# A change to a kernel

A Trainium2 kernel in raw Bass. Each change is traced through the code before it is run; then its result is given, and at the end why.

## The inputs

From the reference program:

~~~python
D_MODEL = 2048
BATCH = 1
SEQ = 512
DEPTH = 1
DEC_BATCH = 1
DEC_SEQ = 32
PAST_LEN = 256
CHUNK = 64
N_META = 16
MIX_WIDTH = D_MODEL
HEAD_DIM = 128
ATTN_WIDTH = MIX_WIDTH // 2
CONV_WIDTH = MIX_WIDTH - ATTN_WIDTH
N_HEADS = ATTN_WIDTH // HEAD_DIM
CONV_GROUP = 128
CONV_K = 3
D_FF = ((8 * D_MODEL // 3 + 255) // 256) * 256
IN_WIDTH = 3 * ATTN_WIDTH + 3 * CONV_WIDTH
SPLITS = [ATTN_WIDTH, 2 * ATTN_WIDTH, 3 * ATTN_WIDTH, 3 * ATTN_WIDTH + CONV_WIDTH, 3 * ATTN_WIDTH + 2 * CONV_WIDTH]
Q_BLOCK = 128
EPS = 1e-6
SB_SCALE = HEAD_DIM ** -0.5
kernel_name = "hymba_stickbreak_shortconv_stream_step"
_drawn_inputs = setup_inputs
def setup_inputs(seed: int = 0) -> dict:
    key = jax.random.key(seed)
    ks = jax.random.split(key, 20)
    f32 = jnp.float32
    def nrm(k, shape, scale):
        return jax.random.normal(k, shape, f32) * scale
    def gain(k, shape):
        return 1.0 + 0.05 * jax.random.normal(k, shape, f32)
    return {
        "x_prompt": nrm(ks[0], (BATCH, SEQ, D_MODEL), 1.0),
        "x_sample": nrm(ks[1], (DEC_BATCH, DEC_SEQ, D_MODEL), 1.0),
        "cache_k": nrm(ks[2], (DEPTH, DEC_BATCH, PAST_LEN, N_HEADS, HEAD_DIM), 1.0),
        "cache_v": nrm(ks[3], (DEPTH, DEC_BATCH, PAST_LEN, N_HEADS, HEAD_DIM), 1.0),
        "state_conv": nrm(ks[4], (DEPTH, DEC_BATCH, CONV_K - 1, CONV_WIDTH), 1.0),
        "meta": nrm(ks[5], (N_META, D_MODEL), 1.0),
        "w_in": nrm(ks[6], (DEPTH, D_MODEL, IN_WIDTH), D_MODEL ** -0.5),
        "w_out": nrm(ks[7], (DEPTH, MIX_WIDTH, D_MODEL), MIX_WIDTH ** -0.5),
        "conv_w": nrm(ks[8], (DEPTH, CONV_K, CONV_WIDTH), CONV_K ** -0.5),
        "g_pre_mix": gain(ks[9], (DEPTH, D_MODEL)),
        "g_post_mix": gain(ks[10], (DEPTH, D_MODEL)),
        "g_attn_out": gain(ks[11], (DEPTH, ATTN_WIDTH)),
        "g_conv_out": gain(ks[12], (DEPTH, CONV_WIDTH)),
        "g_pre_ffn": gain(ks[13], (DEPTH, D_MODEL)),
        "g_post_ffn": gain(ks[14], (DEPTH, D_MODEL)),
        "w_gate": nrm(ks[15], (DEPTH, D_MODEL, D_FF), D_MODEL ** -0.5),
        "w_up": nrm(ks[16], (DEPTH, D_MODEL, D_FF), D_MODEL ** -0.5),
        "w_down": nrm(ks[17], (DEPTH, D_FF, D_MODEL), D_FF ** -0.5),
    }
def setup_inputs(seed=0):
    import zlib
    import numpy as np
    out = dict(_drawn_inputs(seed))
    spreads = {}
    factors = {}
    for name, (base, spread) in spreads.items():
        noise = np.random.default_rng([zlib.crc32(name.encode()), seed]).standard_normal(out[name].shape)
        drawn = base * np.exp(spread * noise) if base else spread * noise
        out[name] = __import__('jax').numpy.asarray(drawn.astype(out[name].dtype))
    for name, factor in factors.items():
        out[name] = (out[name] * factor).astype(out[name].dtype)
    return out
~~~

## The kernel

This version passes the check below. Parts that the changes do not touch are left out, as marked.

~~~python
from contextlib import ExitStack
import concourse.bass as bass
from concourse import mybir
F32 = mybir.dt.float32
F32R = mybir.dt.float32r
ALU = mybir.AluOpType
ACT = mybir.ActivationFunctionType
P = 128
EPS = 1e-6
def build_layer(nc, x_prompt, x_sample, cache_k, cache_v, state_conv, meta, w_in, w_out, conv_w,
                g_pre_mix, g_post_mix, g_attn_out, g_conv_out, g_pre_ffn, g_post_ffn,
                w_gate, w_up, w_down,
                y_prompt, y_sample, new_k_prompt, new_v_prompt, new_conv_prompt,
                new_k_sample, new_v_sample, new_conv_sample, h_scratch):
    D = x_prompt.shape[2]
    SEQ = x_prompt.shape[1]
    NMETA = meta.shape[0]
    TP = NMETA + SEQ
    TS = x_sample.shape[1]
    T = TP + TS
    HALF = T // 2
    LATE = slice(NMETA, T)
    LHALF = (T - NMETA) // 2
    KC = D // P
    HEADS = cache_k.shape[3]
    GROUPS = conv_w.shape[2] // P
# ... lines 27 to 30 left out
    QB = MAIN // P
    SCALE = float(P) ** -0.5
    assert ((T - NMETA) % 4, QB, TAIL, TS, PAST, HEADS, GROUPS) == (0, 4, 16, 32, 2 * P, 8, 8)
# ... lines 34 to 45 stand in the diff
    T_FF = IN_T + OUT_T
    KH = KC // 2
    TH = (T - NMETA) // 2
# ... lines 49 to 61 left out
    BANK = 512
# ... lines 63 to 65 left out
    ZW = B3 + queries_of[3]
# ... lines 67 to 77 left out
    with ExitStack() as ctx:
        slab = ctx.enter_context(nc.sbuf_tensor("slab", [P, 212736 // 4], F32))
        slab_at = nc.sbuf_base - 212736
        def sb_at(name, at, shape, dt=F32):
            return nc.alloc_sbuf_tensor_at(name, shape, dt, offset=slab_at + at)
        def sem(name):
            return ctx.enter_context(nc.semaphore(name))
# ... lines 85 to 95 left out
        rstd = sb_at("rstd", 208896, [P, T])
        buf_g = sb_at("buf_g", 114816, [P, T])
# ... lines 98 to 110 left out
        at = 0
        qkv_f, at = carve(at, 3 * T)
        bT, at = carve(at, T)
        cT, at = carve(at, T)
        vtok_f, at = carve(at, 6 * P)
        ktok_f, at = carve(at, 6 * P)
        soft, at = carve(at, ZW)
        relu, at = carve(at, ZW)
        kc_tok_f, at = carve(at, 2 * P)
        kcT, at = carve(at, 2 * P)
        vc_f, at = carve(at, 2 * P)
        uext, at = carve(at, TP + TS + 4)
        ulast_f, at = carve(at, 4 * GROUPS)
        assert at <= KC * T
        qkv = qkv_f.rearrange("p (c t) -> p c t", c=3)
        vT, kT, qT = (qkv[:, c, :] for c in range(3))
        y_conv = sb_at("y_conv", 112640, [P, T - NMETA])
        vtok = vtok_f.rearrange("p (j d) -> p j d", j=6)
        ktok = ktok_f.rearrange("p (j d) -> p j d", j=6)
        kc_tok = kc_tok_f.rearrange("p (j d) -> p j d", j=2)
        vc = vc_f.rearrange("p (j d) -> p j d", j=2)
# ... lines 132 to 169 left out
        y_sq_sum = sb_at("y_sq_sum", 87040 + 2 * TL * 4, [P, TL])
        def y_of(c):
# ... lines 172 to 178 stand in the diff
        x_tok = [wide[:, j * D:(j + 1) * D] for j in range(QB)] + [misc[:, 0:D]]
        H_NEAR = 12
        end = D + H_NEAR * T
        h_near = misc[:, D:end].rearrange("p (s t) -> p s t", s=H_NEAR)
        h_more = sb_at("h_more", 120832, [P, KC - H_NEAR, T])
        col_rows = wide[0:NCOL, QB * D:QB * D + P]
        assert end <= KC * T
# ... lines 186 to 194 left out
        ps = ctx.enter_context(nc.psum_tensor("ps", [P, 8, 512], F32))
# ... lines 196 to 200 left out
        bank_a, bank_b, bank_c, bank_d = (ps[:, 4 + j, :] for j in range(4))
# ... lines 202 to 228 left out
        in_done = sem("in_done")
        in_copied = sem("in_copied")
        in_added = sem("in_added")
        in_stored = [sem(f"in_stored{j}") for j in range(2)]
# ... lines 233 to 235 left out
        hi_ready = sem("hi_ready")
        lo_ready = sem("lo_ready")
        first_used = sem("first_used")
        chunk_done = sem("chunk_done")
        chunk_copied = sem("chunk_copied")
        kc_loaded = sem("kc_loaded")
        vc_loaded = sem("vc_loaded")
        kc_turned = sem("kc_turned")
        kc_copied = sem("kc_copied")
        v_turned = sem("v_turned")
        v_copied = sem("v_copied")
        k_turned = sem("k_turned")
        k_copied = sem("k_copied")
        ends_turned = sem("ends_turned")
        ends_copied = sem("ends_copied")
        k_stored = sem("k_stored")
        v_stored = sem("v_stored")
        qkv_loaded = sem("qkv_loaded")
        qkv_scaled = sem("qkv_scaled")
        z_ready = sem("z_ready")
        abs_ready = sem("abs_ready")
# ... lines 257 to 263 left out
        w_made = sem("w_made")
        w_ready = sem("w_ready")
        o_ready = sem("o_ready")
        o_copied = sem("o_copied")
# ... lines 268 to 270 left out
        norm_summed = sem("norm_summed")
        norm_log = sem("norm_log")
# ... lines 273 to 278 stand in the diff
        ulast_turned = sem("ulast_turned")
        ulast_copied = sem("ulast_copied")
# ... lines 281 to 351 left out
        block = ctx.enter_context(nc.Block())
        WIDER = 8
        def out_tile(phase, k):
            return 4 * phase[1] + k if phase[0] == 4 else -1
        def raw_slot(phase, k):
            if phase[0] == FRONT_T:
                return in_raw[:, k % 4, :]
            if out_tile(phase, k) == 4 * KC + 5:
                return last_early[:, :]
            if out_tile(phase, k) == 4 * KC + 4:
                return t2_raw[:, :, :].rearrange("p k n -> p (k n)")
            if out_tile(phase, k) >= WIDER and k % 4 >= 2:
                return raw_more[:, (k % 2) * TK * P:(k % 2 + 1) * TK * P]
            return w_raw[:, (k % 2) * TK * P:(k % 2 + 1) * TK * P]
        def raw_loaded(phase, k):
            o = out_tile(phase, k)
            if o >= WIDER:
                in_place = (o - WIDER) // 4 + 1
                if k % 4 >= 2:
                    return out_loaded[k % 2], 16 * in_place
                return w_loaded[k % 2], 16 * (loads_of((4, WIDER // 4, T_OUT), k % 2 - 2) - FRONT_T // 2 + in_place)
            if phase[0] == FRONT_T:
                return in_loaded[k % 4], 16 * (k // 4 + 1)
            return w_loaded[k % 2], 16 * (loads_of(phase, k) - FRONT_T // 2)
        def in_arrived(j, b):
            return in_loaded[b], 16 * (FRONT_T // 4 + j + 1)
        SUMS_STEP = (SQUARES + 2) // 3
        assert SUMS_STEP + 1 < IN_STEPS
# ... lines 380 to 382 left out
        def last_in_slot(slot):
            return max(i for i in range(7 * IN_STEPS - SLOTS, 7 * IN_STEPS) if i % SLOTS == slot)
# ... lines 385 to 398 left out
        def out_quarter(j, t, n):
            return in_out[:, (j + FRONT // 2) % 2, n, t * HALF:(t + 1) * HALF]
        def in_copies(j, q):
# ... lines 402 to 408 stand in the diff
            return 2 * c + 1 if c < HEADS else 2 * (c - HEADS) + 2
        def round_weights(phase, k):
            t = tile_no(phase, k)
            nc.scalar.wait_ge(*raw_loaded(phase, k))
            if FRONT_T <= t < FRONT_T + SLOTS:
                nc.scalar.wait_ge(in_done, last_in_slot(t % SLOTS) + 1)
            elif out_tile(phase, k) >= 4 * KC + SLOTS:
                nc.scalar.wait_ge(product_done, k - SLOTS + 1)
            elif not known(t) or t >= SLOTS:
                nc.scalar.wait_ge(*tile_used(phase, k - SLOTS))
            nc.scalar.copy(w_hi[:, k % SLOTS, :], raw_slot(phase, k)).then_inc(hi_ready, 1)
        def rest_of_weights(phase, k, engine=nc.vector):
            t = tile_no(phase, k)
            engine.wait_ge(hi_ready, t + 1)
            engine.tensor_tensor(w_lo[:, k % SLOTS, :], raw_slot(phase, k),
                                 w_hi[:, k % SLOTS, :].bitcast(F32), ALU.subtract).then_inc(lo_ready, 1)
        def multiply(slot, nk, width, col, x_hi, x_lo, x_at, out, ks, first, last):
# ... lines 426 to 429 left out
            for k in ks:
                for w, x, begins, ends in ((hi, x_hi, first and k == 0, False), (hi, x_lo, False, False),
                                           (lo, x_hi, False, last and k == nk - 1)):
                    for h in range(2):
                        mm = nc.tensor.matmul(out[:, h, :], w[:, k, col:col + width],
# ... lines 435 to 507 left out
        AW = HEADS * P
# ... lines 509 to 513 left out
        def _(sp):
# ... lines 515 to 524 left out
            def load(phase, k, src):
# ... lines 526 to 532 left out
                elif o >= WIDER + 2:
                    sp.wait_ge(norm_summed, HEADS + GROUPS)
                elif t < FRONT_T:
# ... lines 536 to 539 left out
                dst = raw_slot(phase, k).rearrange("p (k n) -> p k n", k=src.shape[-2])
                sp.dma_start(dst, src).then_inc(raw_loaded(phase, k)[0], 16)
# ... lines 542 to 549 stand in the diff
            def load_first(k):
                c, half = k // 2, k % 2
                at_col = HEAD_COLS[c // 2] + c % 2 * P
                load(phase0, k, w_in_v[:, TK * half:TK * (half + 1), at_col:at_col + P])
# ... lines 554 to 566 left out
            def load_in_tile(j, b):
                if j:
                    sp.wait_ge(in_lo, 7 * (j - 1) + {IN_B11: T1, IN_B12: T3, IN_B21: T4, IN_B22: B22}[b] + 1)
                else:
# ... lines 571 to 577 stand in the diff
            load_first(0)
            load_x(1)
# ... lines 580 to 598 left out
            sp.wait_ge(in_lo, 7 * (IN_STEPS - 1) + T1 + 1)
            for p in range(GROUPS // 2):
                load_groups(p)
            def load_out(q):
                at_col = q % (KC // 2) * 2 * P
# ... lines 604 to 608 left out
            sp.wait_ge(mixed, HEADS + GROUPS)
            sp.wait_ge(conv_stored, 32)
            sp.wait_ge(k_stored, 48 * HEADS)
            sp.wait_ge(v_stored, 48 * HEADS)
# ... lines 613 to 665 left out
        def _(pe):
# ... lines 667 to 686 left out
            def turn(out, src, n):
                return nc.tensor.transpose(out, src, ident[0:n, 0:n])
            pe.wait_ge(const_ready, 4)
            for c in range(KC + 3):
                if c < KC:
# ... lines 692 to 701 left out
                    mm.then_inc(x_turned, 1)
                if c == 1:
                    pe.wait_ge(cols_loaded, 16 * 8)
                    turn(bank_d[:, 0:NCOL], col_rows, NCOL).then_inc(cols_turned, 1)
                if c >= 3:
                    k = c - 3
                    if k % TK == 0:
                        pe.wait_ge(lo_ready, k // TK + 1)
                    pe.wait_ge(x_ready, k + 1)
                    mm = multiply(k // TK, TK, P, 0, act_hi, act_lo, k // TK * TK, acc[0], [k % TK],
                                  k < TK, k >= TK)
                    if k % TK == TK - 1:
                        mm.then_inc((first_used, chunk_done)[k // TK], 1)
            pe.wait_ge(h_left, KC)
            pe.wait_ge(h_right, KC)
            def input_sums():
                pe.wait_ge(diag_ready, 1)
                for j in range(QB + 1):
                    n = P if j < QB else TAIL + TS
                    mm = nc.tensor.matmul((bank_a, bank_b)[j // 4][:, j % 4 * P:j % 4 * P + n], neg1[0:n, :],
                                          diag[0:n, j * P:j * P + n], start=j % 4 == 0, stop=True,
                                          skip_group_check=True)
                mm.then_inc(ms_ready, 1)
            def row_sums(added_up, made, total, square):
                pe.wait_ge(added_up, KC - 1)
                for part, x in enumerate((total, square)):
                    if part:
                        pe.wait_ge(made, KC)
                    for h, bank in enumerate((bank_a, bank_b)):
                        mm = nc.tensor.matmul(bank[:, 0:LHALF], neg1[:, :], x[:, h * LHALF:(h + 1) * LHALF],
                                              start=part == 0, stop=part == 1)
                mm.then_inc(ms_ready, 1)
            def into(out, w, x, start=False):
                return nc.tensor.matmul(out, w, x, start=start, stop=True, skip_group_check=True)
            def scores(a):
                pe.wait_ge(qkv_scaled, a + 1)
                pe.wait_ge(kc_copied, a + 1)
                if a == 0:
# ... lines 740 to 746 stand in the diff
                into(bank_c[:, B3 - B2:ZW - B2], kT[:, 3 * P:4 * P], qT[:, 3 * P:TP])
                for j in range(2):
                    at_b = BC - B1 + j * TS
                    into(bank_b[:, at_b:at_b + TS], kcT[:, j * P:(j + 1) * P], qT[:, TP:T])
                into(bank_b[0:TAIL, BTT - B1:BANK], kT[:, MAIN:TP], qT[:, MAIN:TP])
                into(bank_b[0:TS, BNN - B1:BTT - B1], kT[:, TP:T], qT[:, TP:T]).then_inc(z_ready, 1)
            def exponents(a):
# ... lines 754 to 762 left out
                def last_queries(i, n):
                    end = key_block_at[i] % BANK + queries_of[i]
# ... lines 765 to 778 left out
            def attend(a, bank_free):
                pe.wait_ge(w_ready, a + 1)
                pe.wait_ge(ends_copied, a + 1)
                pe.wait_ge(vc_loaded, 16 * (a + 1))
                pe.wait_ge(*bank_free)
                v = vtok
                for j in range(QB):
                    n = queries_of[j]
                    into(bank_d[:, BANK - n:BANK], v[:, j, :], soft[:, key_block_at[j]:key_block_at[j] + n],
                         start=j == 0)
                into(bank_d[:, BANK - TAIL:BANK], v[0:TAIL, QB, :], soft[0:TAIL, BTT:B2])
                for j in range(2):
                    into(bank_c[:, 0:TS], vc[:, j, :], soft[:, BC + j * TS:BC + (j + 1) * TS], start=j == 0)
                into(bank_c[:, 0:TS], v[0:TS, QB + 1, :], soft[0:TS, BNN:BTT]).then_inc(o_ready, 1)
            def norm_sums(n, *bank_free):
                pe.wait_ge(sq_split, n + 1)
                pe.wait_ge(*bank_free)
                into(bank_d, neg1_r[:, :], sq_hi, start=True)
                into(bank_d, neg1_r[:, :], sq_lo)
                into(bank_c[:, norm_ends_at(n)], neg1, buf_e[:, TP:T]).then_inc(norm_summed, 1)
            def turn_cache(i, *bank_free):
# ... lines 800 to 806 stand in the diff
                pe.wait_ge(*bank_free)
                for j in range(QB):
                    mm = turn(bank_d[:, j * P:(j + 1) * P], src[:, j * P:(j + 1) * P], P)
                mm.then_inc(done, 1)
            def turn_ends(i):
                pe.wait_ge(v_copied, i + 1)
                for j, src in enumerate((vT, kT)):
                    turn(bank_d[0:TAIL, j * P:(j + 1) * P], src[:, MAIN:TP], P)
                    mm = turn(bank_d[0:TS, (2 + j) * P:(3 + j) * P], src[:, TP:T], P)
                mm.then_inc(ends_turned, 1)
# ... lines 817 to 820 left out
            for j in range(IN_STEPS):
                if j == SUMS_STEP + 1:
                    input_sums()
                for q in range(7):
                    i = 7 * j + q
                    pe.wait_ge(in_lo, i + 1)
                    if j == 0:
                        if q == B11:
                            pe.wait_ge(chunk_copied, FRONT - 1)
                        if q == T3:
                            pe.wait_ge(chunk_copied, FRONT)
# ... lines 832 to 846 left out
                    for k in range(KH):
                        for w, part in ((hi, 0), (hi, 1), (lo, 0)):
                            mm = nc.tensor.matmul(in_bank(j, "acababa"[q]), w[:, k, :], in_x(q, part, k),
                                                  start=q in (B11, B21, T3) and k == 0 and w is hi and part == 0,
# ... lines 851 to 878 stand in the diff
            no_points = [lambda: None] * 4
            def last_norm_and_rows():
                norm_sums(HEADS + GROUPS - 1, norm_log, HEADS + GROUPS - 1)
                pe.wait_ge(u_ends, GROUPS)
                turn(bank_a[0:4 * GROUPS, 0:P], ulast_f, P).then_inc(ulast_turned, 1)
            def mix_chunk(c):
                return mix_split[c // TK], c % TK + 1
            def out_part(e, half, ks):
# ... lines 887 to 889 left out
                for k in ks:
                    c = TK * half + k
                    for w, part in ((hi, 0), (hi, 1), (lo, 0)):
                        x = mx_lo[t][:, (c + 1) % KC, :] if part else mx_hi[t][:, c, :]
                        mm = nc.tensor.matmul(ps[:, n % 4, 0:TH], w[:, k, :], x,
                                              start=c == 0 and w is hi and part == 0,
                                              stop=c == KC - 1 and w is lo, skip_group_check=True)
                if ks[-1] == TK - 1:
                    mm.then_inc((first_used, chunk_done)[half], 1)
            def out_sums(t):
                for part, (x, added_up) in enumerate(((buf_g[:, tokens_of(t)], (sq_added, (KC - 1) * (t + 1))),
# ... lines 901 to 903 left out
                    mm = nc.tensor.matmul(ps[:, 4 + 2 * t, 0:TH], neg1[:, :], x, start=part == 0, stop=part == 1)
                mm.then_inc(ms_ready, 1)
            pe.wait_ge(chunk_copied, CH_OUT)
            lag = 2
            for at in range(KC + lag):
                for e, n in ((0, at), (1, at - lag)):
                    if not 0 <= n < KC:
                        continue
                    c = MIX_ORDER[n]
                    if c % TK == 0:
                        pe.wait_ge(lo_ready, T_OUT + 2 * e + c // TK + 1)
# ... lines 915 to 921 stand in the diff
                    pe.wait_ge(out_copied, e - 3)
                if e == KC:
                    pe.wait_ge(mix_late, 4)
                for half in range(2):
                    pe.wait_ge(lo_ready, T_OUT + 2 * e + half + 1)
                    out_part(e, half, list(range(TK)))
# ... lines 928 to 934 left out
            def pre_product(k):
                step, half, n = EARLY_TILES[k]
                out = plain_bank(1, 0, n) if step == 1 else step_bank(PLAIN, "ac"[half])
                pe.wait_ge(lo_ready, T_OUT + 4 * KC + k + 1)
# ... lines 939 to 942 left out
            def plain_product(out, w_high, w_low, x, begins, x_made=None):
                hi, lo = (w.rearrange("p (k n) -> p k n", k=KH) for w in (w_high, w_low))
                for c in range(KH):
                    if x_made is not None and c % 4 == 0:
                        pe.wait_ge(xs_lo, x_made + c // 4)
                    for w, part in ((hi, 0), (hi, 1), (lo, 0)):
                        mm = nc.tensor.matmul(out, w[:, c, :], x[:, part, c, :],
                                              start=begins and c == 0 and w is hi and part == 0,
                                              stop=c == KH - 1 and w is lo, skip_group_check=True)
                mm.then_inc(product_done, 1)
            def h2_sums(g):
# ... lines 954 to 956 left out
                if g == 3:
                    mm.then_inc(ms_ready, 1)
# ... lines 959 to 1061 left out
            def turn_unit(u, is_y):
# ... lines 1063 to 1071 left out
                for c in range(4 * g, 4 * g + 4):
                    src = y_of(c) if is_y else h2_back[:, c, :]
                    mm = turn(turned_bank(u, is_y)[0:n, (c - 4 * g) * P:(c - 4 * g + 1) * P],
                              src[:, j * P:j * P + n], P)
                mm.then_inc((h_turned, y_turned)[is_y], 1)
# ... lines 1077 to 1086 left out
            token_sums(y_sq_last[:, 3, :], ends=True).then_inc(ms_ready, 1)
# ... lines 1088 to 1094 left out
        def _(act):
            A = nc.scalar.activation
            kp = new_k_prompt[0, 0].rearrange("t h d -> h t d")
            vp = new_v_prompt[0, 0].rearrange("t h d -> h t d")
            ks = new_k_sample[0, 0].rearrange("t h d -> h t d")
            vs = new_v_sample[0, 0].rearrange("t h d -> h t d")
            kc_v = cache_k[0, 0].rearrange("(j p) h d -> p j h d", p=P)
            vc_v = cache_v[0, 0].rearrange("(j p) h d -> p j h d", p=P)
            def load_cache(cache, i, dst, done):
                act.dma_start(dst, cache[:, :, bass.ds(i, 1), :].rearrange("p j h d -> p (j h) d"))\
# ... lines 1105 to 1110 stand in the diff
                act.dma_start(prompt[bass.ds(i, 1), MAIN:TP, :].rearrange("h p d -> p (h d)"),
                              src[0:TAIL, QB, :]).then_inc(done, 16)
                act.dma_start(sample[bass.ds(i, 1), :, :].rearrange("h p d -> p (h d)"),
                              src[0:TS, QB + 1, :]).then_inc(done, 16)
            def make_rstd(r):
                act.wait_ge(ms_ready, r + 1)
                if r:
                    out = rstd[:, tokens_of((r - 1) // 2)]
# ... lines 1119 to 1128 left out
            def norm_factor(n):
                act.wait_ge(norm_summed, n + 1)
                A(buf_e[:, TP:T], bank_c[:, norm_ends_at(n)], ACT.Ln, scale=-1.0 / P, bias=eps[:, 0:1])
                A(buf_e[:, NMETA:TP], bank_d, ACT.Ln, scale=-1.0 / P, bias=eps[:, 0:1]).then_inc(norm_log, 1)
                act.wait_ge(norm_log, n + 1)
                A(buf_e[:, LATE], buf_e[:, LATE], ACT.Exp, scale=-0.5).then_inc(norm_ready, 1)
            parts = ((bank_a, 0, 512), (bank_b, 512, 512), (bank_c, B2, ZW - B2))
            def soft_begin(a):
                act.wait_ge(z_ready, a + 1)
                for bank, at_z, n in parts:
                    A(soft[:, at_z:at_z + n], bank[:, 0:n], ACT.Abs)
                for bank, at_z, n in parts:
                    last = A(relu[:, at_z:at_z + n], bank[:, 0:n], ACT.Relu)
                last.then_inc(abs_ready, 1)
            def soft_finish(a):
                act.wait_ge(abs_ready, a + 1)
                A(soft, soft, ACT.Exp, scale=-1.0).then_inc(exp_ready, 1)
                act.wait_ge(exp_ready, a + 1)
                A(soft, soft, ACT.Ln, bias=1.0).then_inc(log_ready, 1)
            def softplus_high(a):
                act.wait_ge(sp_ready, a + 1)
                A(sp_hi, relu, ACT.Copy).then_inc(sp_hi_ready, 1)
            def weights_of(a):
                act.wait_ge(e_ready, a + 1)
                for bank, at_z, n in parts:
                    last = A(soft[:, at_z:at_z + n], bank[:, 0:n], ACT.Exp)
                last.then_inc(w_made, 1)
            def square_mix(src, n, ready):
                act.wait_ge(*ready)
                if n > 0:
                    act.wait_ge(mixed, n)
                A(buf_e[:, LATE], src, ACT.Square).then_inc(sq_ready, 1)
                act.wait_ge(sq_ready, n + 1)
                A(sq_hi, buf_e[:, NMETA:TP], ACT.Copy).then_inc(sq_hi_ready, 1)
# ... lines 1163 to 1222 left out
            def store_front(s):
                act.wait_ge(chunk_copied, 2 * s + 2)
                act.dma_start(qkv_scr[:, s, :, :], in_out[:, s % 2, :, :]).then_inc(in_stored[s % 2], 16)
# ... lines 1226 to 1235 left out
            for j in range(IN_STEPS):
# ... lines 1237 to 1243 left out
                act.wait_ge(in_stored[s % 2], 16 * (s // 2))
# ... lines 1245 to 1263 left out
            for j in range(2):
                act.wait_ge(in_stored[j], 16)
# ... lines 1266 to 1311 stand in the diff
            def mix_high(c):
                act.wait_ge(first_used, CH_OUT)
                act.wait_ge(mixed, mixed_with(c))
                nc.scalar.copy(mx_hi[0][:, c, :], wide_c[:, c, tokens_of(0)]).then_inc(mix_hi, 1)
            def mix_high_late(g):
# ... lines 1317 to 1331 stand in the diff
            act.wait_ge(ulast_copied, 1)
            rows = relu[0:4 * GROUPS, 0:P]
            act.dma_start(new_conv_prompt[0, 0].rearrange("a (g p) -> (a g) p", p=P), rows[0:2 * GROUPS, :])\
               .then_inc(conv_stored, 16)
            act.dma_start(new_conv_sample[0, 0].rearrange("a (g p) -> (a g) p", p=P),
                          rows[2 * GROUPS:4 * GROUPS, :]).then_inc(conv_stored, 16)
# ... lines 1338 to 1347 left out
            act.wait_ge(mixed, end)
# ... lines 1349 to 1535 left out
        def _(dve):
# ... lines 1537 to 1541 left out
            def copy_chunk(no, par, out, late=False):
                dve.wait_ge(chunk_done, no + 1)
                if late:
                    ins = V.tensor_tensor(in_halves(out[:, LATE]), acc_late[par], in_halves(rstd[:, LATE]), ALU.mult)
                else:
                    ins = V.tensor_tensor(in_halves(out[:, 0:T]), acc[par], in_halves(rstd[:, :]), ALU.mult)
                ins.then_inc(chunk_copied, 1)
            def scale_qkv(i):
                dve.wait_ge(qkv_loaded, 16 * (i + 1))
                V.scalar_tensor_tensor(out=qT[:, LATE], in0=qT[:, LATE], scalar=SCALE, in1=rstd[:, LATE],
                                       op0=ALU.mult, op1=ALU.mult)
                V.tensor_tensor(kT, kT, rstd[:, :], ALU.mult)
                V.tensor_tensor(vT, vT, rstd[:, :], ALU.mult).then_inc(qkv_scaled, 1)
            def mix(n, src, at_col, c):
                dve.wait_ge(norm_ready, n + 1)
                V.scalar_tensor_tensor(out=wide_c[:, c, LATE], in0=src, scalar=column(at_col), in1=buf_e[:, LATE],
                                       op0=ALU.mult, op1=ALU.mult).then_inc(mixed, 1)
            def mix_head(a):
                mix(2 * a, buf_g[:, LATE], C_ATTN + a, a)
            def mix_group(g):
                mix(2 * g + 1, y_conv[:, :], C_CONV + g, HEADS + g)
            def rest_of_squares(n):
                dve.wait_ge(sq_hi_ready, n + 1)
                V.tensor_tensor(sq_lo, buf_e[:, NMETA:TP], sq_hi.bitcast(F32), ALU.subtract)\
                    .then_inc(sq_split, 1)
            def ends(a):
                dve.wait_ge(ends_turned, a + 1)
                V.tensor_copy(vtok[0:TAIL, QB, :], bank_d[0:TAIL, 0:P])
                V.tensor_copy(ktok[0:TAIL, QB, :], bank_d[0:TAIL, P:2 * P])
                V.tensor_copy(vtok[0:TS, QB + 1, :], bank_d[0:TS, 2 * P:3 * P])
                V.tensor_copy(ktok[0:TS, QB + 1, :], bank_d[0:TS, 3 * P:4 * P]).then_inc(ends_copied, 1)
            def softplus(a):
                dve.wait_ge(log_ready, a + 1)
                V.tensor_tensor(relu, relu, soft, ALU.add).then_inc(sp_made, 1)
            def softplus_rest(a):
                dve.wait_ge(sp_hi_ready, a + 1)
                V.tensor_tensor(sp_lo, relu, sp_hi.bitcast(F32), ALU.subtract).then_inc(sp_split, 1)
            def outputs(a):
# ... lines 1580 to 1586 stand in the diff
                    if j:
                        dve.wait_ge(conv_step, 4 * g + j)
                    for to, n, at_u in ((0, SEQ, NMETA), (SEQ, TS, TP + 2)):
                        x = uext[:, at_u + j:at_u + j + n]
                        if j == 0:
                            last = V.tensor_scalar(y_conv[:, to:to + n], x, taps[0], None, ALU.mult)
                        else:
# ... lines 1594 to 1601 stand in the diff
                V.tensor_tensor(uext[:, 2:2 + HALF], acc[par][:, 0, :], cT[:, 0:HALF], ALU.mult)
                V.tensor_tensor(uext[:, 2 + HALF:2 + TP], acc[par][:, 1, 0:TP - HALF], cT[:, HALF:TP],
                                ALU.mult)
                V.tensor_tensor(uext[:, 4 + TP:4 + T], acc[par][:, 1, TP - HALF:HALF], cT[:, TP:T],
                                ALU.mult).then_inc(chunk_copied, 1)
                state = cols[:, C_STATE:C_STATE + 2 * GROUPS].rearrange("p (a g) -> p a g", a=2)
                V.tensor_copy(uext[:, 2 + TP:4 + TP].unsqueeze(2), state[:, :, bass.ds(g, 1)])
                dve.wait_ge(chunk_copied, no + 1)
                V.tensor_copy(ulast[:, 0:2, bass.ds(g, 1)], uext[:, TP:2 + TP].unsqueeze(2))
                V.tensor_copy(ulast[:, 2:4, bass.ds(g, 1)], uext[:, 2 + T:4 + T].unsqueeze(2))\
                    .then_inc(u_ends, 1)
# ... lines 1613 to 1621 left out
            V.tensor_copy(cols[:, :], bank_d[:, 0:NCOL]).then_inc(cols_ready, 1)
# ... lines 1623 to 1735 left out
            V.memset(bank_b[:, BNN - B1:BANK], 0.0).then_inc(bank_b_clear, 1)
            scale_qkv(0)
# ... lines 1738 to 1783 stand in the diff
                dve.wait_ge(*mix_rounded(c))
                if c == KC - 1:
                    dve.wait_ge(chunk_done, CH_OUT)
                V.tensor_tensor(mx_lo[0][:, (c + 1) % KC, :], wide_c[:, c, tokens_of(0)], mx_hi[0][:, c, :].bitcast(F32),
                                ALU.subtract).then_inc(mix_split[1], 1)
            def mix_rest_late(g):
                dve.wait_ge(mix_hi, KC + g + 1)
                for c, n in ((4 * g, 4),) if g < 3 else ((12, 3), (15, 1)):
                    at = (c + 1) % KC
# ... lines 1793 to 1805 stand in the diff
            dve.wait_ge(ulast_turned, 1)
            V.tensor_copy(relu[0:4 * GROUPS, 0:P], bank_a[0:4 * GROUPS, 0:P]).then_inc(ulast_copied, 1)
            def scale_mix(t, g):
# ... lines 1809 to 1811 left out
                V.tensor_tensor(mix_out, mix_out, rstd[:, tokens_of(t)].unsqueeze(1).broadcast_to([P, 4, TH]), ALU.mult)\
# ... lines 1813 to 2152 left out
~~~

## The check

Each version is built for the chip and then run in the instruction-level simulator with its race detector on. The run must end, and the outputs must be finite and agree with the reference within bounds. A version can fail by a data race, a semaphore race, a deadlock, NaN or inf, wrong values, a read of memory that it has not written, or a refusal by the build. The simulator fills memory that was never written with NaN and refuses most reads of bytes that still belong to an earlier tile. The race detector takes semaphore waits and drains, with what follows from them, as order. Queue order serves between TensorE's matmuls and transposes, except in the row-tile case below; on another engine it does not order a compute instruction's write after an earlier compute instruction's read, whatever the distance. It also counts as data races, when nothing orders them, two engines on one PSUM bank and 32-partition quadrant, reads included; two matmuls from different row tiles of one tiling mode into one bank and quadrant; and two Pool instructions in which different Q7 cores both read or both write the same 16 partitions, the cores being counted from each operand's start partition. A wait on an engine's compute instruction covers its earlier compute instructions. Most reads of SBUF or PSUM bytes last written under another tensor's name are refused, padding included.

## Change 1, to the kernel above

~~~diff
--- before.py
+++ after.py
@@ -34,12 +34,13 @@
     TK = 8
     LEAD = 3
     SLOTS = 4
-    PAIR_T = 12
+    PAIR_T = 8
     FRONT = 4
     FRONT_T = 2 * FRONT
     IN_T = FRONT_T + PAIR_T * GROUPS // 2
     QKV_STEPS = 3 * HEADS // 2
-    IN_STEPS = QKV_STEPS - FRONT // 2
+    SEVEN_STEPS = QKV_STEPS + GROUPS // 2
+    IN_STEPS = SEVEN_STEPS - FRONT // 2
     OUT_T = 4 * KC + 6
     CH_OUT = IN_T // 2
     T_OUT = IN_T
@@ -172,7 +173,7 @@
             return y_parts[c // KH][:, c % KH, :]
         ff_scr = [nc.dram_tensor(f"ff_{part}_scr", (P, 7, FF // 2, TH), F32, kind="Internal").ap()
                   for part in ("hi", "lo")]
-        qkv_scr = nc.dram_tensor("qkv_scr", (P, QKV_STEPS, 2, T), F32, kind="Internal").ap()
+        qkv_scr = nc.dram_tensor("qkv_scr", (P, SEVEN_STEPS, 2, T), F32, kind="Internal").ap()
         sp_hi, sp_lo = (ff[:, :, :].rearrange("p f t -> p (f t)")[:, 0:ZW] for ff in (ff_hi, ff_lo))
         sq_hi = ff_hi[:, :, :].rearrange("p f t -> p (f t)")[:, ZW + P:ZW + P + SEQ]
         sq_lo = ff_lo[:, :, :].rearrange("p f t -> p (f t)")[:, ZW:ZW + SEQ]
@@ -273,6 +274,8 @@
         norm_ready = sem("norm_ready")
         mixed = sem("mixed")
         bank_b_clear = sem("bank_b_clear")
+        c_loaded = sem("c_loaded")
+        c_scaled_once = sem("c_scaled_once")
         c_scaled = sem("c_scaled")
         u_ends = sem("u_ends")
         conv_step = sem("conv_step")
@@ -402,7 +405,9 @@
             return 4 * j + {B11: 1, T2: 2, T3: 3, B22: 4}[q]
         def in_adds(j, q):
             return 3 * j + {B21: 1, T1: 2, T4: 3}[q]
-        MIX_ORDER = list(range(7)) + [8, 9, 10, 7] + list(range(11, KC))
+        MIX_ORDER = list(range(7)) + list(range(8, KC - 1)) + [7, KC - 1]
+        def kc_bank(i):
+            return bank_a if i else bank_d
         def mix_rounded(c):
             return mix_hi, MIX_ORDER.index(c) + 1
         def mixed_with(c):
@@ -542,8 +547,8 @@
             def load_groups(p):
                 phase = (PAIR_T, p, FRONT_T)
                 for k in range(PAIR_T):
-                    u, c, half = k // 6, k % 6 // 2, k % 2
-                    at_col = 3 * AW + c * GROUPS * P + (2 * p + u) * P
+                    u, c, half = k // 4, k % 4 // 2, k % 2
+                    at_col = 3 * AW + 2 * c * GROUPS * P + (2 * p + u) * P
                     load(phase, k, w_in_v[:, TK * half:TK * (half + 1), at_col:at_col + P])
             HEAD_COLS = (2 * AW, AW, 0)
             phase0 = (FRONT_T, 0, 0)
@@ -571,7 +576,10 @@
                     sp.wait_ge(lo_ready, FRONT_T - 3 + b)
                 s = j + FRONT // 2
                 half, n = {IN_B11: (0, 0), IN_B12: (0, 1), IN_B21: (1, 0), IN_B22: (1, 1)}[b]
-                at_col = HEAD_COLS[s % 3] + (2 * (s // 3) + n) * P
+                if s < QKV_STEPS:
+                    at_col = HEAD_COLS[s % 3] + (2 * (s // 3) + n) * P
+                else:
+                    at_col = 3 * AW + GROUPS * P + (2 * (s - QKV_STEPS) + n) * P
                 sp.dma_start(in_raw[:, b, :].rearrange("p (k n) -> p k n", k=TK),
                              w_in_v[:, TK * half:TK * (half + 1), at_col:at_col + P]).then_inc(in_loaded[b], 16)
             load_x(0)
@@ -740,7 +748,6 @@
                     pe.wait_ge(bank_b_clear, 1)
                 else:
                     pe.wait_ge(o_copied, a)
-                    pe.wait_ge(norm_log, 2 * a - 1)
                 into(bank_a, kT[:, 0:P], qT[:, NMETA:TP], start=True)
                 into(bank_b[:, 0:queries_of[1]], kT[:, P:2 * P], qT[:, P:TP], start=True)
                 into(bank_c[:, 0:B3 - B2], kT[:, 2 * P:3 * P], qT[:, 2 * P:TP], start=True)
@@ -800,7 +807,7 @@
                 pe.wait_ge(kc_loaded, 16 * (i + 1))
                 pe.wait_ge(*bank_free)
                 for j in range(2):
-                    mm = turn(bank_d[:, j * P:(j + 1) * P], kc_tok[:, j, :], P)
+                    mm = turn(kc_bank(i)[:, j * P:(j + 1) * P], kc_tok[:, j, :], P)
                 mm.then_inc(kc_turned, 1)
             def turn_main(src, done, copied, bank_free):
                 pe.wait_ge(*copied)
@@ -851,28 +858,33 @@
                                                   stop=k == KH - 1 and w is lo, skip_group_check=True)
                     mm.then_inc(in_done, 1)
             def unit(p, u, i):
-                conv_before, att = 2 * i - 1, 2 * i
-                def begin_keys():
+                att_before, conv_before = 2 * i - 2, 2 * i - 1
+                def att_norm():
+                    pe.wait_ge(abs_ready, i + 1)
+                    norm_sums(att_before, o_copied, i)
+                def keys_and_exponents():
                     turn_main(kT, k_turned, (ends_copied, i + 1), (ends_copied, i + 1))
+                    exponents(i)
                 def conv_norm():
                     pe.wait_ge(w_made, i + 1)
                     norm_sums(conv_before, k_copied, i + 1)
+                def cache_and_attend():
+                    if i + 1 < HEADS:
+                        turn_cache(i + 1, w_made, i + 1)
+                    attend(i, (norm_log, conv_before + 1) if i else (k_copied, 1))
                 at_point = {
                     1: lambda: scores(i),
-                    3: lambda: turn_main(vT, v_turned, (qkv_scaled, i + 1), (norm_log, att - 1) if i else (kc_copied, 1)),
-                    4: lambda: turn_ends(i),
-                    5: begin_keys,
-                    6: lambda: exponents(i),
-                    9: lambda: attend(i, (norm_log, conv_before + 1) if i else (k_copied, 1)),
+                    4: lambda: turn_main(vT, v_turned, (qkv_scaled, i + 1), (norm_log, att_before + 1) if i else (kc_copied, 1)),
+                    5: lambda: turn_ends(i),
+                    6: keys_and_exponents,
+                    8: cache_and_attend,
                 }
                 if i:
-                    at_point[8] = lambda: conv_norm()
-                if i + 1 < HEADS:
-                    at_point[11] = lambda: turn_cache(i + 1, o_copied, i + 1)
-                at_point[12] = lambda: norm_sums(att, *((kc_copied, i + 2) if i + 1 < HEADS else (o_copied, i + 1)))
-                for c in range(3):
+                    at_point[3] = att_norm
+                    at_point[7] = conv_norm
+                for c in range(2):
                     points = [at_point.get(4 * c + m, lambda: None) for m in range(1, 5)]
-                    chunk((PAIR_T, p, FRONT_T), 6 * u + 2 * c, FRONT + 3 * i + c, points, c == 0)
+                    chunk((PAIR_T, p, FRONT_T), 4 * u + 2 * c, FRONT + 2 * i + c, points, c == 0)
             turn_cache(0, cols_ready, 1)
             for i in range(HEADS):
                 unit(i // 2, i % 2, i)
@@ -915,7 +927,9 @@
                     if e == 0:
                         pe.wait_ge(*mix_chunk(c))
                     out_part(e, c // TK, [c % TK])
-                if at == 7:
+                if at == 6:
+                    norm_sums(HEADS + GROUPS - 2, o_copied, HEADS)
+                if at == 13:
                     last_norm_and_rows()
             for e in range(2, 2 * KC):
                 if e >= 4:
@@ -1105,6 +1119,10 @@
                    .then_inc(done, 16)
             def load_qkv(i):
                 act.dma_start(qkv, qkv_scr[:, 3 * (i // 2):3 * (i // 2) + 3, i % 2, :]).then_inc(qkv_loaded, 16)
+            def load_c(i):
+                if i:
+                    act.wait_ge(chunk_copied, FRONT + 2 * i)
+                act.dma_start(cT, qkv_scr[:, QKV_STEPS + i // 2, i % 2, :]).then_inc(c_loaded, 16)
             def store_head(prompt, sample, i, src, done):
                 act.dma_start(prompt[bass.ds(i, 1), 0:MAIN, :].rearrange("h (j p) d -> p (h j) d", p=P),
                               src[:, 0:QB, :]).then_inc(done, 16)
@@ -1266,46 +1284,46 @@
             load_qkv(0)
             load_cache(kc_v, 0, kc_tok, kc_loaded)
             load_cache(vc_v, 0, vc, vc_loaded)
+            load_c(0)
             for k in range(2):
                 round_weights((PAIR_T, 0, FRONT_T), k)
             in_finish(IN_STEPS - 1)
             round_weights((PAIR_T, 0, FRONT_T), 2)
             for j in range(2):
-                act.wait_ge(in_stored[j], 16 * QKV_STEPS // 2)
+                act.wait_ge(in_stored[j], 16 * SEVEN_STEPS // 2)
             def unit(p, u, i):
-                conv_before, att = 2 * i - 1, 2 * i
-                for s in range(6):
-                    if s == 0 and i:
-                        norm_factor(att - 2)
-                    if s == 1:
-                        soft_finish(i)
-                    round_weights((PAIR_T, p, FRONT_T), 6 * u + s + LEAD)
-                    if s == 0:
-                        soft_begin(i)
-                        act.wait_ge(kc_turned, i + 1)
-                        if i + 1 < HEADS:
-                            load_cache(kc_v, i + 1, kc_tok, kc_loaded)
-                    if s == 1:
-                        softplus_high(i)
-                    if s == 2:
-                        if i:
-                            square_mix(y_conv[:, :], conv_before, (conv_step, 4 * i))
-                        act.wait_ge(k_copied, i + 1)
-                        act.wait_ge(ends_copied, i + 1)
-                        store_head(kp, ks, i, ktok, k_stored)
-                        store_head(vp, vs, i, vtok, v_stored)
-                        if i + 1 < HEADS:
-                            act.wait_ge(k_turned, i + 1)
-                            load_qkv(i + 1)
-                    if s == 3:
-                        weights_of(i)
-                        if i:
-                            norm_factor(conv_before)
-                    if s == 5:
-                        square_mix(buf_g[:, LATE], att, (o_copied, i + 1))
-                        if i + 1 < HEADS:
-                            act.wait_ge(o_ready, i + 1)
-                            load_cache(vc_v, i + 1, vc, vc_loaded)
+                att_before, conv_before = 2 * i - 2, 2 * i - 1
+                def tile(s):
+                    round_weights((PAIR_T, p, FRONT_T), 4 * u + s + LEAD)
+                if i:
+                    square_mix(buf_g[:, LATE], att_before, (o_copied, i))
+                    load_cache(vc_v, i, vc, vc_loaded)
+                    load_c(i)
+                tile(0)
+                soft_begin(i)
+                act.wait_ge(kc_turned, i + 1)
+                if i + 1 < HEADS:
+                    load_cache(kc_v, i + 1, kc_tok, kc_loaded)
+                soft_finish(i)
+                if i:
+                    norm_factor(att_before)
+                softplus_high(i)
+                tile(1)
+                tile(2)
+                if i:
+                    square_mix(y_conv[:, :], conv_before, (conv_step, 4 * i))
+                act.wait_ge(v_copied, i + 1)
+                act.wait_ge(ends_copied, i + 1)
+                store_head(vp, vs, i, vtok, v_stored)
+                tile(3)
+                act.wait_ge(k_copied, i + 1)
+                store_head(kp, ks, i, ktok, k_stored)
+                if i + 1 < HEADS:
+                    act.wait_ge(k_turned, i + 1)
+                    load_qkv(i + 1)
+                weights_of(i)
+                if i:
+                    norm_factor(conv_before)
             for i in range(HEADS):
                 unit(i // 2, i % 2, i)
             end = HEADS + GROUPS
@@ -1317,15 +1335,15 @@
                 act.wait_ge(chunk_done, CH_OUT)
                 nc.scalar.copy(mx_hi[1][:, 4 * g:4 * g + 4, :], wide_c[:, 4 * g:4 * g + 4, tokens_of(1)])\
                     .then_inc(mix_hi, 1)
-            for c in MIX_ORDER[:TK - 1]:
+            for c in MIX_ORDER[:10]:
                 mix_high(c)
+            square_mix(buf_g[:, LATE], end - 2, (o_copied, HEADS))
+            for c in MIX_ORDER[10:KC - 2]:
+                mix_high(c)
+            round_weights((4, 0, T_OUT), LEAD)
             norm_factor(end - 2)
-            round_weights((4, 0, T_OUT), LEAD)
-            for c in MIX_ORDER[TK - 1:10]:
-                mix_high(c)
+            mix_high(HEADS - 1)
             square_mix(y_conv[:, :], end - 1, (conv_step, 4 * GROUPS))
-            for c in MIX_ORDER[10:KC - 1]:
-                mix_high(c)
             norm_factor(end - 1)
             round_weights((4, 0, T_OUT), LEAD + 1)
             mix_high(KC - 1)
@@ -1580,7 +1598,7 @@
                 dve.wait_ge(o_ready, a + 1)
                 V.tensor_copy(buf_g[:, NMETA:TP], bank_d)
                 V.tensor_copy(buf_g[:, TP:T], bank_c[:, 0:TS]).then_inc(o_copied, 1)
-            def conv(g):
+            def conv_taps(g):
                 dve.wait_ge(u_ends, g + 1)
                 taps = [column(g + C_CONVW + GROUPS * j) for j in range(3)]
                 for j in range(3):
@@ -1594,8 +1612,14 @@
                             last = V.scalar_tensor_tensor(out=y_conv[:, to:to + n], in0=x, scalar=taps[j],
                                                           in1=y_conv[:, to:to + n], op0=ALU.mult, op1=ALU.add)
                     last.then_inc(conv_step, 1)
+            def conv_gate(g):
                 dve.wait_ge(conv_step, 4 * g + 3)
                 V.tensor_tensor(y_conv[:, :], y_conv[:, :], bT[:, LATE], ALU.mult).then_inc(conv_step, 1)
+            def scale_c(i):
+                dve.wait_ge(c_loaded, 16 * (i + 1))
+                V.tensor_tensor(cT, cT, rstd[:, :], ALU.mult).then_inc(c_scaled_once, 1)
+                dve.wait_ge(c_scaled_once, i + 1)
+                V.tensor_tensor(cT, cT, rstd[:, :], ALU.mult).then_inc(c_scaled, 1)
             def conv_input(no, par, g):
                 dve.wait_ge(chunk_done, no + 1)
                 dve.wait_ge(c_scaled, g + 1)
@@ -1738,46 +1762,46 @@
             V.memset(uext[:, 0:2], 0.0)
             rest_of_weights((PAIR_T, 0, FRONT_T), 0)
             dve.wait_ge(kc_turned, 1)
-            V.tensor_copy(kcT, bank_d[:, 0:2 * P]).then_inc(kc_copied, 1)
+            V.tensor_copy(kcT, kc_bank(0)[:, 0:2 * P]).then_inc(kc_copied, 1)
             for k in range(1, LEAD):
                 rest_of_weights((PAIR_T, 0, FRONT_T), k)
             def unit(p, u, i):
-                no = FRONT + 3 * i
-                for s in range(6):
-                    rest_of_weights((PAIR_T, p, FRONT_T), 6 * u + s + LEAD)
-                    if s == 0:
-                        if i:
-                            conv(i - 1)
-                            mix_head(i - 1)
-                        dve.wait_ge(v_turned, i + 1)
-                        dve.wait_ge(v_stored, 48 * i)
-                        V.tensor_copy(vtok[:, 0:QB, :], bank_d.rearrange("p (j d) -> p j d", d=P)).then_inc(v_copied, 1)
-                        softplus(i)
-                        dve.wait_ge(k_stored, 48 * i)
-                        ends(i)
-                        copy_chunk(no, (3 * u) % 2, bT, late=True)
-                    if s == 1:
-                        softplus_rest(i)
-                        dve.wait_ge(k_turned, i + 1)
-                        V.tensor_copy(ktok[:, 0:QB, :], bank_d.rearrange("p (j d) -> p j d", d=P)).then_inc(k_copied, 1)
-                    if s == 2 and i:
-                        rest_of_squares(2 * i - 1)
-                    if s == 3:
-                        copy_chunk(no + 1, (3 * u + 1) % 2, cT)
-                        dve.wait_ge(chunk_copied, no + 2)
-                        V.tensor_tensor(cT, cT, rstd[:, :], ALU.mult).then_inc(c_scaled, 1)
-                    if s == 4:
-                        if i:
-                            mix_group(i - 1)
-                        if i + 1 < HEADS:
-                            scale_qkv(i + 1)
-                        outputs(i)
-                    if s == 5:
-                        rest_of_squares(2 * i)
-                        if i + 1 < HEADS:
-                            dve.wait_ge(kc_turned, i + 2)
-                            V.tensor_copy(kcT, bank_d[:, 0:2 * P]).then_inc(kc_copied, 1)
-                        conv_input(no + 2, (3 * u + 2) % 2, i)
+                no = FRONT + 2 * i
+                def tile(s):
+                    rest_of_weights((PAIR_T, p, FRONT_T), 4 * u + s + LEAD)
+                tile(0)
+                if i:
+                    conv_taps(i - 1)
+                    conv_gate(i - 1)
+                scale_c(i)
+                softplus(i)
+                dve.wait_ge(v_turned, i + 1)
+                dve.wait_ge(v_stored, 48 * i)
+                V.tensor_copy(vtok[:, 0:QB, :], bank_d.rearrange("p (j d) -> p j d", d=P)).then_inc(v_copied, 1)
+                if i:
+                    mix_head(i - 1)
+                softplus_rest(i)
+                dve.wait_ge(k_stored, 48 * i)
+                ends(i)
+                tile(1)
+                copy_chunk(no, 0, bT, late=True)
+                dve.wait_ge(k_turned, i + 1)
+                V.tensor_copy(ktok[:, 0:QB, :], bank_d.rearrange("p (j d) -> p j d", d=P)).then_inc(k_copied, 1)
+                tile(2)
+                if i:
+                    rest_of_squares(2 * i - 1)
+                tile(3)
+                if i + 1 < HEADS:
+                    scale_qkv(i + 1)
+                if i:
+                    mix_group(i - 1)
+                conv_input(no + 1, 1, i)
+                if i + 1 < HEADS:
+                    dve.wait_ge(kc_turned, i + 2)
+                    V.tensor_copy(kcT, kc_bank(i + 1)[:, 0:2 * P]).then_inc(kc_copied, 1)
+                outputs(i)
+                if i + 1 < HEADS:
+                    rest_of_squares(2 * i)
             for i in range(HEADS):
                 unit(i // 2, i % 2, i)
             def mix_rest(c):
@@ -1793,13 +1817,18 @@
                     last = V.tensor_tensor(mx_lo[1][:, at:at + n, :], wide_c[:, c:c + n, tokens_of(1)],
                                            mx_hi[1][:, c:c + n, :].bitcast(F32), ALU.subtract)
                 last.then_inc(mix_late, 1)
-            conv(GROUPS - 1)
+            for c in (8, 9, 10):
+                mix_rest(c)
+            rest_of_squares(HEADS + GROUPS - 2)
+            conv_taps(GROUPS - 1)
+            conv_gate(GROUPS - 1)
+            rest_of_weights((4, 0, T_OUT), LEAD)
+            for c in (11, 12):
+                mix_rest(c)
             mix_head(HEADS - 1)
-            rest_of_weights((4, 0, T_OUT), LEAD)
-            for c in range(TK, KC - 1):
+            for c in (13, 14):
                 mix_rest(c)
-                if c == 10:
-                    rest_of_squares(HEADS + GROUPS - 1)
+            rest_of_squares(HEADS + GROUPS - 1)
             rest_of_weights((4, 0, T_OUT), LEAD + 1)
             mix_group(GROUPS - 1)
             mix_rest(KC - 1)
~~~

### Trace

1. Hunks in diff order.
 - `PAIR_T` goes from 12 to 8. `IN_STEPS` goes from 10 to 14 (12 + 4 − 2), and `IN_T` from 56 to 40.
 - `qkv_scr` gets 16 steps.
 - Semaphores `c_loaded` and `c_scaled_once` are added.
 - `MIX_ORDER` is reordered, and `kc_bank` puts the cache turn in bank_a for i > 0.
 - `load_groups` now covers b and u only (2 chunks, 4 tiles per unit). `load_in_tile` fetches the c columns in steps 12 to 15.
 - `scores` loses its `norm_log` wait.
 - The PE unit is reordered over 8 points, and the attention norm moves to the next unit. The last attention norm moves to `at == 6`.
 - ACT gains `load_c`. Its unit and tail are reordered.
 - DVE splits `conv`, gains `scale_c`, and its unit and tail are reordered.

2. Removed wait in `scores(a)`. Do reads of bank_c from the earlier norm stay ordered? The attention norm 2a−2 now comes after `scores(a)`. Norm 2a−3 is covered by `attend(a-1, (norm_log, 2a-2))`. The attend output is covered by `pe.wait_ge(o_copied, a)`. Closed.

3. Attention norm at point 3. It writes bank_d and part of bank_c. `pe.wait_ge(abs_ready, i + 1)` covers the ACT reads of z, and `o_copied, i` covers DVE. `turn_main(vT…)` then waits for `norm_log` 2i−1, whose increment sits on the second Ln, after the bank_c Ln. Norms 2i−2 and 2i−1 now share one clearing of bank_c, the `start=True` in `scores`. `norm_ends_at` is left out, so its columns are not checked here.

4. `kc_bank`: `turn_cache(i+1, w_made, i+1)` writes bank_a after ACT has read all of it. DVE copies on `kc_turned, i + 2`. `scores(i+1)` waits for `kc_copied` i+2. PE finished reading `kcT` in `scores(i)`, before that turn. Ordered.

5. `cT`: `load_c(i)` waits for `chunk_copied` ≥ 4 + 2i. Unit i−1 makes copies 4+2(i−1)+1 and 4+2i, the latter in `conv_input`, which is the last reader of `cT`. For i = 1 the value is 6, reached by `conv_input(5,1,0)`. `scale_c` waits for 16(i+1), and between its two multiplies waits for `c_scaled_once`. Ordered.

6. `mixed` counts: `mix_head(i-1)` makes 2i−1 and `mix_group(i-1)` makes 2i. `square_mix(att_before)` waits for 2i−2, made in unit i−1, and the convolution square waits for 2i−1, made by `mix_head(i-1)` earlier in the DVE unit. No cycle is visible.

7. Tail: `MIX_ORDER` is 0..6, 8..14, 7, 15. ACT issues [:10] = 0..6, 8, 9, 10, then [10:14] = 11..14, then 7, then 15. The indices agree with `mix_rounded`. DVE's `mix_rest` runs 8, 9, 10, 11, 12, 13, 14, 15, matching `c % TK + 1`. PE at `at == 6` needs `sq_split` 15, which DVE makes after 8, 9, 10, and these depend only on ACT's first ten. Consistent.

8. The constant `PAIR_T = 8`. `FRONT_T = 2 * FRONT` is also 8. The pair phases are `(PAIR_T, p, FRONT_T)` = (8, p, 8), and the front phase is `(FRONT_T, 0, 0)` = (8, 0, 0). Is the first element used to tell phases apart? Yes. `raw_slot` has `if phase[0] == FRONT_T: return in_raw[:, k % 4, :]`, and `raw_loaded` has `if phase[0] == FRONT_T: return in_loaded[k % 4], 16 * (k // 4 + 1)`. Before the change 12 ≠ 8, so pair tiles went to `w_raw` and `w_loaded`. Now both tests succeed for pair phases; `out_tile` tests phase[0] == 4 and does not intervene.

9. Numbers. Pair p = 0, k = 0: SP loads into `in_raw[:, 0, :]` and increments `in_loaded[0]`. ACT's `round_weights((8,0,8), 0)` waits for `in_loaded[0]` ≥ 16. Front tiles k = 0 and 4 had already brought it to 32. `in_arrived(13, b)` needs 16·(2+13+1) = 256, so the value is about 256 by then. The wait is met at once and proves nothing about the new DMA. p = 1, k = 4 waits for 32, and p = 3, k = 7 waits for 32 on `in_loaded[3]`. No pair wait ever exceeds 48 (k = 8 to 10), all passed long before.

10. Can another wait order the new DMA before the read? In `round_weights` the others are `in_done` for the first `SLOTS` tiles and `tile_used` later. Both come from PE and concern the high-part slots, not the arrival of weights. `rest_of_weights` waits only for `hi_ready`, made by ACT's copy, which itself did not wait for the DMA. So ACT and DVE read `in_raw[:, k % 4, :]` with nothing ordering them after the DMA that writes it. The Trainium skill's DMA page says only the full completion count shows that data has landed; here the count is an old one.

11. The other direction: ACT reads pair tiles 0 and 1 before `in_finish(IN_STEPS - 1)`, when those slots belonged to the last front step. SP starts the pair loads after `in_lo` ≥ 7·13+T1+1. The detailed waits of `load` are left out, but the reader side alone already lacks its edge.

12. Further consequence: out tiles still use `w_loaded` with `16 * (loads_of(phase, k) - FRONT_T // 2)`. `loads_of` is left out. If it counts pair tiles as before, those increments now never arrive there, and `round_weights((4, 0, T_OUT), LEAD)` would stop. Overflow tiles k = 8..10 of the last pair also read `in_raw` although `load` for (4, …) writes `w_raw`. These come much later than the first pair tile.

13. Weighing. The phase collision applies on every schedule. Its first effect is an unordered DMA write and ACT read of `in_raw`. A hang on `w_loaded` and wrong values would follow only later. The forecast is a data race, with deadlock as the main alternative.

Verdict before the run: it fails with a data race (chance of passing: 4 in 100).

### Result

The version failed with a data race.

~~~text
RaceCondition: Single-core race (core 0)
READ(in_raw_104) without proper synchronization with prior op WRITE(in_raw_104) that updates panel_loaded0 to 272, but this READ only waited on panel_loaded0 >= 256. The prior op is SDMA packets on HWDGE queue of SP (qSPDynamicHW) engines 0,1,2,3,4,5,6,7,8,9,10,11,12,13,14,15 (#129 on engine 0).
Prior Instruction I-375 :  SP DMACopy wait:S[lo_ready]>=7 out=[dt.float32@in_raw_104_set:[[4096, 128], [128, 8], [1, 128]]] in=[dt.float32@in_w_in_dram_set+3072:[[6144, 128], [786432, 8], [1, 128]]] queue=qSPDynamicHW mode=Copy oob_is_err=True cce_op=AluOpType.bypass single_packet=False ant_dge_precooked=True  update:S[panel_loaded0]+=16
Current Instruction I-20947 : ACT TensorCopy wait:S[in_done]>=97 out=[dt.float32r@w_hi_55_set:[[4096, 128], [1, 1024]]] in=[dt.float32@in_raw_104_set:[[4096, 128], [1, 1024]]]  update:S[hi_ready]++1
~~~

## Trying a fix

Step 8 found it: `PAIR_T` now equals `FRONT_T`. Copy I-375, from column 3072, is pair tile 0; it raises `panel_loaded0` to 272, while ACT reader I-20947 has only 256 behind it. Both printed phase tests must use `phase[2]`, zero only for the front, keeping eight tiles per pair.

~~~diff
--- before.py
+++ after.py
@@ -358,5 +358,5 @@
             return 4 * phase[1] + k if phase[0] == 4 else -1
         def raw_slot(phase, k):
-            if phase[0] == FRONT_T:
+            if phase[2] == 0:
                 return in_raw[:, k % 4, :]
             if out_tile(phase, k) == 4 * KC + 5:
@@ -374,5 +374,5 @@
                     return out_loaded[k % 2], 16 * in_place
                 return w_loaded[k % 2], 16 * (loads_of((4, WIDER // 4, T_OUT), k % 2 - 2) - FRONT_T // 2 + in_place)
-            if phase[0] == FRONT_T:
+            if phase[2] == 0:
                 return in_loaded[k % 4], 16 * (k // 4 + 1)
             return w_loaded[k % 2], 16 * (loads_of(phase, k) - FRONT_T // 2)
~~~

Pair tiles return to `w_raw` and `w_loaded`, so the reader waits for its own copy, and the overflow tiles 8 to 10 agree with the output phase again. The front phase keeps its slots. Left-out helpers such as `loads_of` or `tile_used` may make the same comparison, and the reordered units may hide a second race or a deadlock. The printed counts and waits agree, so a pass is more likely than not. Chance of passing: 70 in 100.

The patched version passed the check.

The run confirms the forecast and shows no second fault; it was not repeated on a chip. The patch cures the fault: ACT waits for the load that it reads, while eight tiles per pair and the new order stay. Nothing of the change is given up. The field `phase[2]` was one choice: any test that holds for the front phase alone, and for neither the pair phases nor the output phases, would serve in those two places. The two hunks were run only together. Left-out tests of `phase[0]` were a guess, as was that no left-out phase has a zero `phase[2]`.

## Why change 1 failed

The deciding rule comes from the message and the Trainium skill's DMA page: a wait for that DMA's full increment orders a reader after a DMA that wrote its bytes, if it is taken by the reader itself, earlier on the reader's engine, or by an instruction that the reader follows through other waits; here ACT's reader had no such wait behind it. Before the change 12 differed from 8, so pair tiles fell through both tests to `w_raw` and their own `w_loaded` count. A chip would be harmed too: `in_done` says nothing about arrival, so ACT can copy stale or half-landed weights (not run).

The trace in hindsight. The verdict before the run was right. Steps 8 to 10 decided it: the colliding 8, the wait of 16 against a count already at 256, and no other edge to the load. Step 11 is false in one clause: pair tiles 0 and 1 stand before `in_finish(IN_STEPS - 1)` in ACT's code, but their slots likely no longer belonged to the last step. Their waits of `in_done` for 97 and 98 come after PE's waits of `in_lo` for 97 and 98, so the `in_lo` condition of SP likely already held (the value of `T1` is left out), and the message names the pair load as the prior operation of the read. The verdict does not rest on that clause. Step 12 rests on the left-out `loads_of`; the stalled `w_loaded` count it names conditionally was not reached in the run. The patched version has neither that nor the overflow tiles reading `in_raw`, since both followed from the same test. Step 3 left the `norm_ends_at` columns open and steps 4 to 7 closed the reordering; the patched version, which keeps those lines, settles them for the simulator.

To carry over. When a change alters a constant that serves as a tag in a tuple, compare its new value with every equality test on that field, and recompute which buffer and semaphore count each tile then gets.
